# A change to a kernel

A Trainium2 kernel in raw Bass. Each change is traced through the code before it is run; then its result is given, and at the end why.

## The inputs

From the reference program:

~~~python
D_MODEL = 1024
BATCH = 1
SEQ = 512
DEPTH = 1
N_META = 16
D_MIX = D_MODEL
GLA_HEADS = 4
GLA_DK = D_MIX // 4 // GLA_HEADS
GLA_DV = D_MIX // 2 // GLA_HEADS
GLA_RANK = 16
GLA_TAU = 16.0
GLA_CHUNK = 64
GLA_PAD = GLA_CHUNK - N_META
SWA_HEADS = 8
SWA_KV_HEADS = 2
SWA_GROUP = SWA_HEADS // SWA_KV_HEADS
SWA_HD = D_MIX // 2 // SWA_HEADS
SWA_WINDOW = 128
SWA_BLOCK = 128
ROPE_DIM = SWA_HD // 4
ROPE_THETA = 500000.0
D_FF = 4 * D_MODEL
EPS = 1e-5
IN_SIZES = (GLA_HEADS * GLA_DK,
            GLA_HEADS * GLA_DK,
            GLA_HEADS * GLA_DV,
            GLA_HEADS * GLA_DV,
            GLA_RANK,
            SWA_HEADS * SWA_HD,
            SWA_KV_HEADS * SWA_HD,
            SWA_KV_HEADS * SWA_HD)
D_IN = sum(IN_SIZES)
CHUNK = 64
Q_BLOCK = 128
EPS_2 = 1e-6
DA_HEADS = 8
DA_HEAD_DIM = 64
DA_WIDTH = DA_HEADS * 2 * DA_HEAD_DIM
ROPE_THETA_2 = 10000.0
ML_HEADS = 4
ML_WIDTH = D_MODEL
ML_HEAD_DIM = ML_WIDTH // ML_HEADS
CONV_WIDTH = 4
D_FF_2 = 2816
def setup_inputs(seed=0):
    out = dict(first_inputs(seed))
    for name, value in second_inputs(seed + 1).items():
        if name != "x":
            out[name + "_2"] = value
    return out
def setup_inputs(seed=0):
    import zlib
    import numpy as np
    out = dict(_drawn_inputs(seed))
    spreads = {}
    factors = {'norm_mix_w': 2.874,
     'gla_norm_w': 5.855,
     'sinks': 64.0,
     'norm_ff_w': 3.049,
     'lambda_q1_2': 23.524,
     'lambda_k1_2': 64.0,
     'lambda_q2_2': 4.304,
     'lambda_k2_2': 2.802,
     'g_subln_2': 4.623,
     'conv_b_2': 8.0,
     'ml_skip_2': 8.0,
     'g_mlnorm_2': 7.05,
     'g_ff2_2': 3.032}
    for name, (base, spread) in spreads.items():
        noise = np.random.default_rng([zlib.crc32(name.encode()), seed]).standard_normal(out[name].shape)
        drawn = base * np.exp(spread * noise) if base else spread * noise
        out[name] = __import__('jax').numpy.asarray(drawn.astype(out[name].dtype))
    for name, factor in factors.items():
        out[name] = (out[name] * factor).astype(out[name].dtype)
    return out
~~~

## The kernel

This version passes the check below. Parts that the changes do not touch are left out, as marked.

~~~python
from contextlib import ExitStack
import numpy as np
import concourse.bass as bass
from concourse import mybir
F32 = mybir.dt.float32
F32R = mybir.dt.float32r
I32 = mybir.dt.int32
ALU = mybir.AluOpType
ACT = mybir.ActivationFunctionType
AX = mybir.AxisListType
P = 128
T = 512
META = 16
# ... lines 14 to 25 left out
MH, MHD = 4, 256
# ... lines 27 to 62 left out
def shape_constants():
# ... lines 64 to 78 left out
    rows = np.zeros((MH, MH, P), np.float32)
    for h in range(MH):
        rows[h, h] = 1
    out["c_rows"] = rows
# ... lines 83 to 98 left out
def build(nc, t, out):
    ctx = ExitStack()
    with ctx:
        def sb(name, shape, dt=F32):
            return ctx.enter_context(nc.sbuf_tensor(name, shape, dt))
        def sem(name):
            return ctx.enter_context(nc.semaphore(name))
        bank = [ctx.enter_context(nc.psum_tensor(f"bank{b}", [P, T], F32)) for b in range(8)]
        stage = sb("stage", [P, STAGES, 1024])
        whi = sb("whi", [P, SPLITS, 1024], F32R)
        wlo = sb("wlo", [P, SPLITS, 1024], F32R)
        H = sb("H", [P, KT, T])
        xhi = sb("xhi", [P, KT, T], F32R)
        xlo = sb("xlo", [P, KT, T], F32R)
        MW = 32
        msel = sb("msel", [P, META])
        sel1 = msel[:, 0:1]
        hidhi = sb("hidhi", [P, 2, T], F32R)
        hidlo = sb("hidlo", [P, 2, T], F32R)
        TILES = 43
        arena = sb("arena", [P, TILES * T])
        def tl(k, n=1):
            return arena[:, k * T:(k + n) * T]
        def tiles(k, n):
            return tl(k, n).rearrange("p (a t) -> p a t", a=n)
        ident = sb("ident", [P, P])
        ones = sb("ones", [P, P])
        rows4 = sb("rows4", [MH, MH, P])
        par = sb("par", [P, 196])
        mods = sb("mods", [P, 72])
        sc = sb("sc", [P, 64])
        small = sb("small", [P, 256])
        um = sb("um", [P, KT, MW])
        pcol, at = {}, 0
        for name in PARAMS:
            pcol[name] = at
            at += int(np.prod(t[name].shape)) // P
        assert at == 196 and pcol["b_ada_2"] == 124
        def pc(name, k=0):
            return par[:, pcol[name] + k:pcol[name] + k + 1]
        zero_col, one_col = sc[:, 0:1], sc[:, 1:2]
        silu_c = sc[:, 2:10]
        gscale = sc[:, 10:34]
        gate_half = sc[:, 34:50]
        lam = sc[:, 50:56]
        sinks = sb("sinks_b", [P, SH])
        eps = sb("eps", [P, 3])
# ... lines 146 to 152 stand in the diff
        chunk_hi, chunk_lo, chunk_done = sem("chunk_hi"), sem("chunk_lo"), sem("chunk_done")
        x_ready = sem("x_ready")
        hid_f32, hid_rounded, hid_ready = sem("hid_f32"), sem("hid_rounded"), sem("hid_ready")
        act_fn = sem("act_fn")
        acc_done, H_added = sem("acc_done"), sem("H_added")
        S = {}
        def s(name):
            if name not in S:
                S[name] = sem(name)
            return S[name]
        class Link:
            def __init__(self, eng, semaphore):
                self.eng, self.sem, self.n = eng, semaphore, 0
            def __call__(self, ins):
                self.n += 1
                ins.then_inc(self.sem, 1)
                self.eng.wait_ge(self.sem, self.n)
        def cols(w, c0, n=P):
            return w[:, c0:c0 + n].rearrange("(k p) n -> p k n", p=P)
        def source(c):
            if c < C_OUT1:
                name, c0 = IN1[c]
                if name == "sq":
                    return [(cols(t["w_in"][0], c0, 64), (0, 64)), (cols(t["w_in"][0], c0 + 256, 64), (64, 128))]
                return [(cols(t["w_in"][0], c0), (0, P))]
            if c < C_FF1:
# ... lines 179 to 211 left out
        gg = sb("gg", [P, 2, META + T])
# ... lines 213 to 235 left out
        tabs = sb("tabs", [P, 2, META + T])
# ... lines 237 to 254 left out
        lrT = sb("lrT", [RANK, META + T])
        T1 = tiles(4, 2)
        rot = tiles(26, 5)
        SW = [tl(k, 5)[:, 0:2176].rearrange("p (u k) -> p u k", u=8) for k in (0, 35)]
        PT = tl(5, 6).rearrange("p (u q) -> p u q", u=6)
        HEADS = [0, 4, 1, 5, 2, 6, 3, 7]
        def turns(b):
            return [(g, kb) for g in range(SKV) for kb in ((0, 1) if b else (1,))] + [(g, 2) for g in range(SKV)]
        turned = [0]
        for b in range(NB):
            turned.append(turned[-1] + len(turns(b)))
        keys_w = gg.rearrange("p a t -> p (a t)")[:, 0:NB * (META + P)]
        mx, nm, es, rs, rden = ([small[:, at:at + 8] for at in (8 * k, 192 + 8 * k)] for k in range(5))
        ssg, rsg = small[:, 40:56], small[:, 56:72]
        acc_ada = tl(0, 18)
        t_ada = tl(18, 2)
        st_ada = [tl(20 + 2 * i, 2) for i in range(3)]
        A, B, E = tiles(0, 8), tiles(8, 8), tiles(32, 8)
        C = tl(16, 8).rearrange("p (b v) -> p b v", b=NB)
        Ct = tiles(16, 8)
        Dt = tiles(24, 8)
        rot2 = [tiles(24, 4), tiles(28, 4), tiles(24, 4), tiles(34, 4)]
        tabs2 = tabs
        chunked = tl(42)
        ex = [[tl(24), tl(25)], [tl(26), tl(27)]]
        am = [tl(28), tl(29)]
        amT = [tl(30).rearrange("p (b q) -> p b q", b=NB), tl(31).rearrange("p (b q) -> p b q", b=NB)]
        oa = [gg[:, k, 0:T] for k in range(2)]
# ... lines 283 to 289 stand in the diff
        offs = [0, 512, 896, 1152]
        DVW = MH * MHD + 2
        d0 = 24 * T
        PTm = [arena[:, d0 + 1280 * m:d0 + 1280 * (m + 1)] for m in range(2)]
        Dv = [arena[:, b * DVW:(b + 1) * DVW] for b in range(NB - 1)] + [arena[:, d0 + 2560:d0 + 2560 + DVW]]
        R4 = [arena[0:MH, at:at + T - J * P] for J, at in enumerate((3 * DVW, 3 * DVW + 512, d0 + 2560 + DVW, d0 + 2816 + DVW))]
        Wb = [tl(40), tl(41)]
        v_at = [0, MHD, MHD * 2 + 1, MHD * 3 + 1]
        den_at = [MHD, 0, MHD, 0]
        num_at = [0, 1, 0, 1]
        obuf = [tabs[:, :, 0:T], gg[:, :, 0:T]]
        grow, yss = tl(8, 2), small[:, 0:16]
        ybank = lambda i: (i + 4) % 8
        mbank = [6, 7, 4, 5]
        pa_of = [[0, 1], [2, 3], [4, 5], [6], [7]]
        pa_bank = [4, 5, 0, 1, 0, 1, 0, 3]
        hn = [[PTm[m][:, I * MHD:(I + 1) * MHD] for I in range(NB)] for m in range(2)]
        cT, em = small[:, 80:112], small[:, 112:128]
        rowst = small[0:MH, 128:160]
        lst, cmx, carry, Gd = rowst[:, 0:4], rowst[:, 4:8], rowst[:, 8:12], rowst[:, 12:28]
        dcol, rcol, ssm, rrc = small[:, 160:168], small[:, 168:176], small[:, 176:184], small[:, 184:192]
        amx, anm = small[:, 0:4], small[:, 4:8]
        asum, ar = small[:, 8:12], small[:, 12:16]
        ass_, ars = small[:, 16:24], small[:, 24:32]
        block = ctx.enter_context(nc.Block())
        @block.sync
        def _(sp):
# ... lines 317 to 319 left out
            def load(c):
# ... lines 321 to 323 left out
                for src, at in parts:
                    dst = stage[:, c % STAGES, :].rearrange("p (k n) -> p k n", k=src.shape[1] if at is None else KT)
                    if at is not None:
                        dst = dst[at[0], at[1], :] if C_OUT1 <= c < C_FF1 else dst[:, :, at[0]:at[1]]
# ... lines 328 to 379 left out
        def _(act):
# ... lines 381 to 395 left out
            def split_hi(n, kt, src, shift=0.0):
# ... lines 397 to 400 left out
                else:
                    ins = A_(xhi[:, kt, :], src, ACT.Identity, bias=shift)
# ... lines 403 to 411 left out
            def norm(k, first=0):
# ... lines 413 to 422 left out
                A_(std4, bank[7][:, 0:NB], ACT.Sqrt, scale=1.0 / D, bias=e).then_inc(s("std_ready"), 1)
# ... lines 424 to 434 left out
            A_(std5, ss5, ACT.Sqrt, scale=1.0 / D, bias=eps[:, 0:1]).then_inc(s("std_ready"), 1)
# ... lines 436 to 446 left out
            A_(wsq, wsq, ACT.Sqrt, bias=eps[:, 1:2])
# ... lines 448 to 465 left out
            def soft_gate():
                act.wait_ge(s("z_ready"), 1)
                for j in range(2):
                    A_(T1[:, j, :], bank[5 + j][:, :], ACT.Abs, bias=pc("b_gate", j))
                    link(A_(e1m[:, j, :], bank[7][:, j * META:(j + 1) * META], ACT.Abs, bias=pc("b_gate", j)))
                A_(T1, T1, ACT.Exp, scale=-1.0)
                link(A_(e1m, e1m, ACT.Exp, scale=-1.0))
                A_(T1, T1, ACT.Ln, bias=1.0)
                A_(e1m, e1m, ACT.Ln, bias=1.0).then_inc(s("softplus"), 1)
# ... lines 475 to 575 left out
            def sw_exp(b):
# ... lines 577 to 580 left out
                for u in range(SH):
                    link(A_(SW[m][:, u, k0:], SW[m][:, u, k0:], ACT.Exp, bias=nm[m][:, u:u + 1], accum_out=rs[m][:, u:u + 1]))
# ... lines 583 to 644 left out
            def own_std():
                act.wait_ge(s("sq_used"), STD_NO[2] - 1)
                A_(std4, bank[7][:, 0:NB], ACT.Sqrt, scale=1.0 / D, bias=eps[:, 0:1]).then_inc(s("std_ready"), 1)
# ... lines 648 to 713 left out
            for i in range(UNITS + 1):
                if i < UNITS:
# ... lines 716 to 718 left out
                    for c in range(2):
                        p = 2 * (i % 2) + c
                        ins = A_(ex[i % 2][c][:, 0:N], ex[i % 2][c][:, 0:N], ACT.Exp, bias=anm[:, p:p + 1], accum_out=asum[:, p:p + 1])
# ... lines 722 to 735 left out
            for kt in range(KT + 1):
                if kt < KT:
                    act.wait_ge(s("conv" if kt % 2 else "conv_even"), kt // 2 + 1)
                    A_(E[:, kt, :], E[:, kt, :], ACT.Silu).then_inc(s("xc_ready"), 1)
                if kt:
                    act.wait_ge(s("xc_ready"), kt)
                    split_hi(5, kt - 1, E[:, kt - 1, :])
            for m in range(3):
                if m == 2:
                    act.wait_ge(s("xm_in"), 16)
                    for kt in range(KT):
                        split_hi(6, kt, Dt[:, kt, :])
                for pair in range(2):
                    c = C_QKV + 2 * m + pair
                    hi(c + AHEAD)
                    for q in range(4):
                        if q < 3:
                            act.wait_ge(s("qkv_done"), 3 * (c - C_QKV) + q + 1)
                        else:
                            act.wait_ge(chunk_done, c + 1)
                        A_((Ct, B, Dt)[m][:, 4 * pair + q, :], bank[q][:, :], ACT.Copy).then_inc(s("qkv_out"), 1)
                    if c == C_QKV:
                        group_squares(7)
                    if c == C_QKV + 1:
                        group_out(7)
# ... lines 761 to 774 stand in the diff
                b, second = divmod(i, 2)
                heads = Dv[b][:, second * T:second * T + 2 * (MHD + 1)].rearrange("p (h v) -> p h v", h=2)[:, :, second:second + MHD]
                if second:
                    A_(Dv[b].rearrange("p (i v) -> p i v", i=2)[:, :, MHD:MHD + 1], ones[:, 0:2].unsqueeze(2), ACT.Copy)
                A_(heads, bank[i % 4][:, :].rearrange("p (h v) -> p h v", h=2), ACT.Copy).then_inc(s("vt_out"), 1)
            def pa_evac(n):
                hi(C_PA + n + AHEAD)
                act.wait_ge(chunk_done, C_PA + n + 1)
                if n:
                    act.wait_ge(s("pa_spilled"), 16 * n)
                A_(pa_st, bank[pa_bank[n]][:, :], ACT.Copy).then_inc(s("pa_out"), 1)
            act.wait_ge(s("rows_ready"), 1)
            for n in pa_of[0]:
                pa_evac(n)
            act.wait_ge(s("cT_ready"), 1)
            A_(em, cT[:, 16:32], ACT.Exp).then_inc(s("em_ready"), 1)
            def weights(h):
                for J in range(NB):
                    i = h * NB + J
                    act.wait_ge(s("wexp_in"), i + 1)
                    if i >= 2:
                        act.wait_ge(s("pm_ready"), i - 1)
                    N = T - J * P
                    A_(Wb[i % 2][:, 0:N], bank[i % 2][:, 0:N], ACT.Exp, bias=cT[:, 4 * J + h:4 * J + h + 1]).then_inc(s("wb_ready"), 1)
            for m in range(2):
                act.wait_ge(s(f"spilled{m}"), 8 * len(SIDE))
            weights(0)
            for h in range(MH):
                if h + 1 < MH:
# ... lines 804 to 811 left out
                if h == MH - 1:
                    act.wait_ge(s("yb_ready"), MH - 1)
# ... lines 814 to 822 left out
            act.wait_ge(s("yb_ready"), MH)
# ... lines 824 to 850 left out
            A_(yss[:, 0:4], yss[:, 0:4], ACT.Sqrt, scale=1.0 / D, bias=eps[:, 1:2]).then_inc(s("ystd"), 1)
        @block.tensor
        def _(pe):
            mm = nc.tensor.matmul
            def three(out, sh, sl, mh, ml, start, stop, **kw):
                mm(out, sh, mh, start=start, stop=False, **kw)
                mm(out, sh, ml, start=False, stop=False, **kw)
                return mm(out, sl, mh, start=False, stop=stop, **kw)
# ... lines 859 to 891 left out
            def norm(k, free):
                for semaphore, value in free:
                    pe.wait_ge(semaphore, value)
                for n, x in enumerate([sq_sum] + sq):
                    pe.wait_ge(*(s("sq_ready"), 8 * SUM_NO[k] + 6 + n) if n else (s("sq_summed"), 5 * SUM_NO[k] + 5))
                    for b in range(NB):
                        ins = mm(bank[7][:, b:b + 1], x[:, b * P:(b + 1) * P], ones[:, 0:1],
                                 start=(n == 0 and b == 0), stop=(n == 2), skip_group_check=True)
                ins.then_inc(s("sq_used"), 1)
            def idle_products(n, b=3):
                for _ in range(n):
                    mm(bank[b][:, 0:P], ones[:, :], ones[:, :], start=True, stop=True)
            def spread(k):
                for b in range(NB):
                    pe.wait_ge(s("diag_ready"), NB * (STD_NO[k] - 2) + b + 1)
                    ins = mm(bank[6][:, b * P:(b + 1) * P], ones[:, :], diag[:, b * P:(b + 1) * P], start=True, stop=True)
# ... lines 908 to 915 left out
                    ins = nc.tensor.transpose(bank[kt % 4][:, b * P:(b + 1) * P], xrow[b][:, kt * P:(kt + 1) * P], ident[:, :])
                ins.then_inc(s("xt_done"), 1)
            pe.wait_ge(s("par_loaded"), 16 * len(PARAMS))
            nc.tensor.transpose(bank[7][:, 0:124], tl(10)[0:124, 0:P], ident[0:124, 0:124])
            nc.tensor.transpose(bank[7][:, 124:196], tl(11)[0:72, 0:P], ident[0:72, 0:72]).then_inc(s("xt_done"), 1)
            def turn_rows(kt):
                for b in range(NB):
                    ins = nc.tensor.transpose(bank[4 + kt % 4][:, b * P:(b + 1) * P], xnorm[b][:, kt * P:(kt + 1) * P], ident[:, :])
                ins.then_inc(s("xt_done"), 1)
            pe.wait_ge(s("consts"), 1)
            idle_products(8, 6)
            pe.wait_ge(s("xt_out"), PAR_OUT + NB)
            for kt in range(4):
                turn_rows(kt)
            pe.wait_ge(s("xt_out"), PAR_OUT + NB + 1)
            pe.wait_ge(s("start_copied"), 3)
            for kt in range(KT):
                ins = nc.tensor.transpose(bank[3][:, kt * META:(kt + 1) * META], mnorm[:, kt * P:(kt + 1) * P], ident[0:META, 0:META])
            ins.then_inc(s("xt_done"), 1)
            def project_turning(c, out):
                wait_split(c)
                for kt in range(KT):
                    pe.wait_ge(x_ready, kt + 1)
                    if kt + 4 < KT:
                        turn_rows(kt + 4)
                    ins = three(out, *w(c, kt), xhi[:, kt, :], xlo[:, kt, :], kt == 0, kt == KT - 1)
# ... lines 942 to 948 stand in the diff
                pe.wait_ge(s("meta_out"), 2)
                for j in range(2):
                    ins = mm(bank[7][:, j * META:(j + 1) * META], g[j], lrT[:, 0:META], start=True, stop=True)
                ins.then_inc(s("z_ready"), 1)
            def meta_parts(c):
                c0, n = META_AFTER[c]
                if c == 0:
                    pe.wait_ge(s("um_ready"), 2)
                else:
                    pe.wait_ge(s("meta_out"), {2: 2, 6: 4, 13: 6, 15: 7}[c])
                col, N = {0: (256, RANK), 2: (0, 256), 6: (256, 256), 13: (0, 256), 15: (256, 256)}[c]
                for half in range(2):
                    for x in (whi, wlo):
                        for g in range(4):
                            kt = 4 * half + g
                            v = (x[:, 0, kt * P:kt * P + N] if n == 1 else
                                 x[:, c0 % SPLITS:c0 % SPLITS + 2, kt * P:(kt + 1) * P]).bitcast(F32)
                            ins = mm(bank[3][32 * g:32 * g + 32, col:col + N], um[:, kt, :], v,
                                     start=(half == 0 and x is whi), stop=(half == 1 and x is wlo), skip_group_check=True)
                return ins
            def meta_sums(n):
                pe.wait_ge(s("meta_out"), (1, 3, 5, 8)[n - 1])
                if n == 1:
                    ins = mm(bank[3][0:RANK, 272:288], mp_lr, msel[:, :], start=True, stop=True)
                elif n == 2:
                    for j in range(2):
                        ins = mm(bank[3][:, j * META:(j + 1) * META], mp_gk[:, j * P:(j + 1) * P], msel[:, :], start=True, stop=True)
                elif n == 3:
                    mm(bank[3][:, 384:384 + META], mp_s[:, 0:P], msel[:, :], start=True, stop=True)
                    ins = mm(bank[3][0:META, 256:384], msel[:, :], mp_s[:, P:2 * P], start=True, stop=True)
                else:
                    ins = mm(bank[3][0:META, :], msel[:, :], mp_gv, start=True, stop=True)
                ins.then_inc(s("meta_sum"), 1)
            def level(n):
# ... lines 983 to 990 left out
                for c in range(NB):
                    for h in range(GH):
                        r0, j, t0 = 64 * (h % 2), h // 2, c * P
                        col = ((c % 2) * 2 + j) * P
                        ins = mm(bank[4 + 2 * (h % 2) + c // 2][:, col:col + P], k[r0:r0 + 64, j, t0:t0 + P],
# ... lines 996 to 1007 left out
            def state_parts():
                meta_sums(4)
                pe.wait_ge(s("kt_out"), 1)
                for n in (1, 2, 3, 0):
                    if n == 0:
                        pe.wait_ge(s("meta_out"), 9)
                    for j in range(2):
                        k, v = (kdmT[:, j * P:(j + 1) * P], vm) if n == 0 else (kdT[:, n - 1, j * P:(j + 1) * P], gv[:, n - 1, :])
                        ins = mm(bank[4 + n][:, j * 256:(j + 1) * 256], k, v[:, j * 256:(j + 1) * 256], start=True, stop=True)
                ins.then_inc(s("st_done"), 1)
            def linear_out():
                pe.wait_ge(s("st_ready"), 1)
                for c in range(NB):
                    for j in range(2):
                        mm(bank[4 + c][:, j * 256:(j + 1) * 256], T1[:, j, c * P:(c + 1) * P], state[:, c, j, :],
                           start=(j == 0), stop=False, skip_group_check=True)
                    for h in range(GH):
                        ins = mm(bank[4 + c][:, h * P:(h + 1) * P], AT[:, c, h, :], gv[:, c, h * P:(h + 1) * P],
# ... lines 1026 to 1060 left out
            def sw_scores(b):
                for n, h in enumerate(HEADS):
# ... lines 1063 to 1067 left out
                    k0, at = P if b == 0 else 0, META + (b - 1) * (META + P)
                    mm(out[:, k0:272], q, keys_w[r0:r0 + 64, at + k0:at + 272], start=True, stop=True).then_inc(s("sw_s"), 1)
# ... lines 1070 to 1080 left out
            for b in range(NB):
# ... lines 1082 to 1084 left out
                for n, (g, kb) in enumerate(turns(b)):
# ... lines 1086 to 1088 left out
                    out, k0, rows = bank[4 + i % 2], (0, P + META, P)[kb], (P, P, META)[kb]
                    for x in range(4):
                        ins = nc.tensor.transpose(out[0:rows, x * P:(x + 1) * P], SW[b % 2][:, 4 * g + x, k0:k0 + rows], ident[:, :])
# ... lines 1092 to 1097 left out
                for kb in ((0, 1, 2) if b else (1, 2)):
                    for g in range(SKV):
# ... lines 1100 to 1102 left out
                        ins = mm(bank[6 + b % 2][64 * g:64 * g + 64, :], v, pt, start=(kb == (0 if b else 1)), stop=(kb == 2))
# ... lines 1104 to 1150 left out
            def ada(q0, q1):
                pe.wait_ge(s("ada_acc"), q1 // 8)
                for q in range(q0, q1):
                    g, r = q % 4, q // 4
                    ins = mm(bank[4][32 * g:32 * g + 32, 0:P], comb[:, 31 - r:63 - r], acc_ada[:, q * P:(q + 1) * P],
# ... lines 1156 to 1160 left out
            def own_parts():
                for n in range(KT):
                    pe.wait_ge(s("own_ready"), n + 1)
                    g = n % 4
                    ins = mm(bank[4][32 * g:32 * g + 32, :], ones[:, 0:32], sq_own[n], start=(n < 4), stop=(n >= 4),
                             skip_group_check=True)
                ins.then_inc(s("col_sums"), 1)
            def own_total():
                pe.wait_ge(s("own_out"), 1)
                for b in range(NB):
                    ins = mm(bank[7][:, b:b + 1], own_sums[:, b * P:(b + 1) * P], sel1, start=True, stop=True)
# ... lines 1172 to 1209 left out
            def scores(i):
# ... lines 1211 to 1215 left out
                for c in range(2):
                    r = slice(64 * c, 64 * c + 64)
                    mm(bank[2 * c + i % 2][:, 0:(b + 1) * P], A[r, h, b * P:(b + 1) * P], B[r, h, 0:(b + 1) * P],
# ... lines 1219 to 1226 left out
            def av(i):
# ... lines 1228 to 1231 left out
                for kb in range(b + 1):
                    ins = mm(bank[5][:, (h % 4) * P:(h % 4 + 1) * P], amT[i % 2][:, kb, :], C[:, kb, h * P:(h + 1) * P],
# ... lines 1234 to 1262 left out
            def gate_logits(m):
                for i in range(8):
                    rows = 32 * (i % 4)
                    ins = mm(bank[7][rows:rows + 8, :], wif[:, 8 * m + i, :], (Ct, B, Dt)[m][:, i, :],
                             start=(m == 0 and i < 4), stop=(m == 2 and i >= 4), skip_group_check=True)
                return ins
            for k in range(6):
                m, pair = divmod(k, 2)
                c = C_QKV + k
                wait_split(c)
                for q in range(4):
                    head, e = 2 * pair + q // 2, q % 2
                    if k:
                        pe.wait_ge(s("qkv_out"), 4 * k + q - 3)
                    for kt in range(2):
                        if k % 4 == 0 or m == 0 or m == 2:
                            pe.wait_ge(x_ready, 8 * (5 if m < 2 else 6) + 2 * head + kt + 1)
                        col = (2 * (q // 2) + kt) * MHD + e * P
                        ins = three(bank[q][:, :], whi[:, c % SPLITS, col:col + P], wlo[:, c % SPLITS, col:col + P],
                                    xhi[:, 2 * head + kt, :], xlo[:, 2 * head + kt, :], kt == 0, kt == 1)
                    ins.then_inc(chunk_done if q == 3 else s("qkv_done"), 1)
                if k == 1:
                    group_turn(7)
                if k == 3:
                    pe.wait_ge(s("ya_out"), 8)
                    pe.wait_ge(s("qkv_out"), 16)
                    gate_logits(0)
                    gate_logits(1)
            pe.wait_ge(s("qkv_out"), 24)
# ... lines 1292 to 1304 stand in the diff
                nc.tensor.transpose(bank[6][:, 4 * J:4 * J + 4], c4[:, J * P:(J + 1) * P], ident[0:MH, 0:MH])
                ins = nc.tensor.transpose(bank[6][:, 16 + 4 * J:20 + 4 * J], f4[:, J * P:(J + 1) * P], ident[0:MH, 0:MH])
            ins.then_inc(s("cT_done"), 1)
            def pb_part(n, part):
                wait_split(C_PB + n)
                for kt in part:
                    if n == 0:
                        pe.wait_ge(x_ready, 8 * 8 + kt + 1)
                    ins = three(bank[n][:, :], *w(C_PB + n, kt), xhi[:, kt, :], xlo[:, kt, :], kt == 0, kt == KT - 1)
                if kt == KT - 1:
                    ins.then_inc(chunk_done, 1)
            def head_scores(h):
                for J in range(NB):
                    i, N = h * NB + J, T - J * P
                    if i >= 2:
                        pe.wait_ge(s("wb_ready"), i - 1)
                    if J < 2 and h >= 2:
                        pe.wait_ge(s("pa_out"), sum(len(x) for x in pa_of[:h]))
                    mm(bank[i % 2][:, 0:N], rows4[:, h, :], R4[J], start=True, stop=False)
                    mm(bank[i % 2][:, 0:P], ident[:, :], after[:, :], start=False, stop=True).then_inc(s("wexp_in"), 1)
                    if i >= 2:
                        pe.wait_ge(s("pm_ready"), i - 1)
                    for e in range(2):
                        ins = mm(bank[2 + i % 2][:, 0:N], B[:, 2 * h + e, J * P:(J + 1) * P], Ct[:, 2 * h + e, J * P:T],
                                 start=(e == 0), stop=(e == 1))
                    ins.then_inc(s("kq_done"), 1)
# ... lines 1331 to 1333 left out
            for h in range(MH):
# ... lines 1335 to 1338 left out
                for I in range(NB):
# ... lines 1340 to 1342 left out
                    for J in range(I + 1):
                        pt = PTm[h % 2][:, offs[J] + (I - J) * P:offs[J] + (I - J + 1) * P]
                        ins = mm(out[:, 0:MHD + 1], pt, Dv[J][:, v_at[h]:v_at[h] + MHD + 1], start=(J == 0), stop=(J == I))
                ins.then_inc(s("num_done"), 1)
                if h + 1 < MH:
                    head_scores(h + 1)
                pe.wait_ge(s("wb_ready"), min(h + 2, MH) * NB)
                if h == MH - 1:
                    pe.wait_ge(s("pa_out"), KT - 1)
                for n in pa_of[h + 1]:
                    pa_chunk(n)
                if h == MH - 1:
# ... lines 1355 to 1390 left out
        def _(dve):
            V = nc.vector
            link = Link(dve, s("dve_link"))
            def lo(c, static=None):
# ... lines 1395 to 1402 left out
                V.tensor_tensor(wlo[:, static % SPLITS, :], stage[:, static % STAGES, :],
                                whi[:, static % SPLITS, :].bitcast(F32), ALU.subtract).then_inc(chunk_lo, 1)
            def split_lo(n, kt, src, shift=None):
                dve.wait_ge(s("x_rounded"), 8 * n + kt + 1)
                if shift is None:
                    ins = V.tensor_tensor(xlo[:, kt, :], src, xhi[:, kt, :].bitcast(F32), ALU.subtract)
                else:
                    ins = V.scalar_tensor_tensor(out=xlo[:, kt, :], in0=src, scalar=shift, in1=xhi[:, kt, :].bitcast(F32),
                                                 op0=ALU.add, op1=ALU.subtract)
# ... lines 1412 to 1444 left out
            link(V.memset(comb[:, 31:32], 1.0))
            V.memset(sc[:, 1:2], 1.0).then_inc(s("consts"), 1)
            for kt in range(5):
                dve.wait_ge(s("xt_done"), kt + 1)
                V.tensor_copy(H[:, kt, :], bank[kt % 4][:, :]).then_inc(s("xt_out"), 1)
            dve.wait_ge(s("xt_done"), PAR_T)
            V.tensor_copy(par[:, :], bank[7][:, 0:196]).then_inc(s("xt_out"), 1)
            dve.wait_ge(s("std_ready"), STD_NO[0])
            link(V.reciprocal(rstd5, std5))
            for b in range(NB):
                V.tensor_scalar(xnorm[b], xrow[b], rstd5[:, b:b + 1], None, ALU.mult).then_inc(s("xt_out"), 1)
            V.tensor_scalar(mnorm, mrow, rstd5[0:META, NB:NB + 1], None, ALU.mult).then_inc(s("xt_out"), 1)
            lo(0)
            for kt in range(KT):
                dve.wait_ge(s("x_rounded"), kt + 1)
                V.scalar_tensor_tensor(out=xlo[:, kt, :], in0=bank[4 + kt % 4][:, :], scalar=pc("norm_mix_w", kt),
                                       in1=xhi[:, kt, :].bitcast(F32), op0=ALU.mult, op1=ALU.subtract).then_inc(x_ready, 1)
                if kt in (1, 3):
                    lo(1 + kt // 2)
            fw = par[:, pcol["final_norm_w"]:pcol["final_norm_w"] + KT]
            V.tensor_tensor(wsq, fw, fw, ALU.mult)
            dve.wait_ge(s("xt_done"), META_T)
            g = par[:, pcol["norm_mix_w"]:pcol["norm_mix_w"] + KT]
            V.tensor_tensor(um[:, :, 0:META], bank[3][:, 0:P].rearrange("p (k t) -> p k t", k=KT),
                            g.unsqueeze(2).to_broadcast([P, KT, META]), ALU.mult).then_inc(s("um_ready"), 1)
# ... lines 1470 to 1476 stand in the diff
                link(V.tensor_tensor_reduce(junk, v[:, 0:64], v[:, 64:128], 1.0, 0.0, ALU.mult, ALU.add, lam[:, j:j + 1]))
            V.tensor_copy(junk[:, 0:1], sc[:, 1:2]).then_inc(s("lam_sums"), 1)
            dve.wait_ge(s("lam_exp"), 1)
            link(V.tensor_scalar(lam[:, 4:5], lam[:, 2:3], lam[:, 3:4], LAMBDA_INIT, ALU.subtract, ALU.add))
            link(V.tensor_scalar(lam[:, 5:6], lam[:, 4:5], -1.0, None, ALU.mult))
            link(V.memset(AT, 0.0))
            link(V.memset(tl(37, 4), 0.0))
            V.memset(rot, 0.0)
            link(V.memset(skmrot, 0.0))
            V.tensor_copy(sc[:, 60:61], sc[:, 1:2]).then_inc(s("rot_zero"), 1)
            def rotate(x, r, cos, sin):
                link(V.tensor_tensor(x, x, cos, ALU.mult))
                link(V.tensor_tensor(r, r, sin, ALU.mult))
                return V.tensor_tensor(x, x, r, ALU.add)
            bx = gg[:, :, META:]
            def halves(x, n):
                v = x.rearrange("p j (n w s) -> p j n w s", w=2, s=n)
                return v[:, :, :, 0, :], v[:, :, :, 1, :]
            def diff(lv):
                n = LEVELS[lv]
                if lv >= 2:
                    dve.wait_ge(s("ql_ready"), lv - 1)
                first, second = halves(bx, n)
                d1, d2 = halves(DE[lv % 2], n)
                r = first[:, :, :, n - 1:n].to_broadcast([P, 2, T // (2 * n), n])
                V.tensor_tensor(d1, r, first, ALU.subtract)
                V.tensor_tensor(d2, second, r, ALU.subtract).then_inc(s("diff_ready"), 1)
# ... lines 1504 to 1511 left out
            def gate_sums():
# ... lines 1513 to 1516 left out
                link(V.tensor_tensor(T1, gg[:, :, META:], T1, ALU.subtract))
                link(V.tensor_tensor(e1m, gg[:, :, 0:META], e1m, ALU.subtract))
# ... lines 1519 to 1534 left out
            def key_diffs():
                dve.wait_ge(s("ql_ready"), len(LEVELS) - 1)
                last = bx.rearrange("p j (c t) -> p j c t", c=NB)
                V.tensor_tensor(DE[1].rearrange("p j (c t) -> p j c t", c=NB),
                                last[:, :, :, P - 1:P].to_broadcast([P, 2, NB, P]), last, ALU.subtract)
                V.tensor_tensor(e1m, gg[:, :, META - 1:META].to_broadcast([P, 2, META]), gg[:, :, 0:META],
                                ALU.subtract).then_inc(s("kdiff_ready"), 1)
# ... lines 1542 to 1681 left out
            def ffn_group(g, base, per, gate, chunk, then_norm=None, before_hidden=None, before_adds=None):
# ... lines 1683 to 1686 left out
                for j in range(2):
# ... lines 1688 to 1699 left out
                    V.tensor_tensor(hidlo[:, j, :], hid_t[j], hidhi[:, j, :].bitcast(F32), ALU.subtract).then_inc(hid_ready, 1)
# ... lines 1701 to 1805 left out
                    lo(C_SIDE + i + AHEAD)
                if 1 <= i <= 4:
                    rotate2_key(3 + i)
                g, ph = divmod(i - 5, 4)
                if ph == 0 and 0 <= g < 7:
                    group_normalise(g)
                if i < UNITS:
                    dve.wait_ge(s("at_exp"), i + 1)
                    link(V.reciprocal(ar[:, p:p + 2], asum[:, p:p + 2]))
                    link(V.tensor_tensor(ar[:, p + 1:p + 2], ar[:, p + 1:p + 2], lam[:, 5:6], ALU.mult))
                    e0, e1 = (x[:, 0:N] for x in ex[i % 2])
                    link(V.tensor_scalar(e1, e1, ar[:, p + 1:p + 2], None, ALU.mult))
                    if i >= 2:
                        dve.wait_ge(s("at_t"), i - 1)
                    V.scalar_tensor_tensor(out=am[i % 2][:, 0:N], in0=e0, scalar=ar[:, p:p + 1], in1=e1,
                                           op0=ALU.mult, op1=ALU.add).then_inc(s("am_ready"), 1)
                if UNITS - KT < i <= UNITS and (i - (UNITS - KT) - 1) % 2:
                    conv(i - (UNITS - KT) - 1)
            for kt in range(KT):
                split_lo(5, kt, E[:, kt, :])
            for k in range(6):
                if k == 1:
                    group_normalise(7)
                if k == 4:
                    for kt in range(KT):
                        split_lo(6, kt, Dt[:, kt, :])
# ... lines 1832 to 1848 stand in the diff
            for I in range(NB - 1):
                link(V.tensor_scalar(carry[:, I + 1:I + 2], carry[:, I:I + 1], cmx[:, I:I + 1], lst[:, I:I + 1], ALU.max, ALU.add))
            for I in range(NB):
                blk = c4[:, I * P:(I + 1) * P]
                ins = V.tensor_tensor_scan(M4[:, I * P:(I + 1) * P], blk, blk, carry[:, I:I + 1], ALU.max, ALU.max)
            link(ins)
            link(V.scalar_tensor_tensor(out=f4, in0=b4, scalar=-1.0, in1=M4, op0=ALU.mult, op1=ALU.subtract))
            V.tensor_copy(sc[:, 56:57], sc[:, 1:2]).then_inc(s("rows_ready"), 1)
            dve.wait_ge(s("vt_done"), 8)
            dve.wait_ge(s("gates_done"), 1)
            for J in range(NB):
                for I in range(J, NB):
                    d = Gd[:, 4 * J + I:4 * J + I + 1]
                    if I == J + 1:
                        link(V.tensor_copy(d, lst[:, J:J + 1]))
                    elif I > J:
                        link(V.tensor_tensor(d, Gd[:, 4 * J + I - 1:4 * J + I], lst[:, I - 1:I], ALU.add))
                    ins = V.tensor_scalar(R4[J][:, (I - J) * P:(I - J + 1) * P], M4[:, I * P:(I + 1) * P], -1.0,
                                          0.0 if I == J else d, ALU.mult, ALU.add)
            ins.then_inc(s("R_ready"), 1)
            dve.wait_ge(s("cT_done"), 1)
            V.tensor_copy(cT, bank[6][:, 0:32]).then_inc(s("cT_ready"), 1)
            for n in pa_of[0]:
                lo(C_PA + n + AHEAD)
            dve.wait_ge(s("em_ready"), 1)
            def weigh(h):
# ... lines 1875 to 1881 left out
            for h in range(MH):
                if h + 1 < MH:
# ... lines 1884 to 1895 left out
                if h == MH - 1:
# ... lines 1897 to 1906 left out
                if h == MH - 1:
# ... lines 1908 to 1915 left out
                if h < MH - 1:
# ... lines 1917 to 1919 left out
            dve.wait_ge(s("yb_ready"), MH)
# ... lines 1921 to 1948 left out
                ffn_group(g, C_FFB, 6, lambda x: gate_half[:, 8 + x:9 + x], lambda j: (C_FFB + 6 * g + j + AHEAD,))
            dve.wait_ge(s("yss_ready"), 1)
            link(V.tensor_tensor(yss[:, 0:4], yss[:, 0:4], yss[:, 4:8], ALU.add))
            V.tensor_copy(yss[:, 8:9], yss[:, 0:1]).then_inc(s("ysum"), 1)
            dve.wait_ge(s("ystd"), 1)
            link(V.reciprocal(yss[:, 4:8], yss[:, 0:4]))
            dve.wait_ge(s("grow_in"), 16)
            for n in range(2 * NB):
                b, half = divmod(n, 2)
                V.scalar_tensor_tensor(out=tl(n), in0=bank[ybank(NB * half + b)][:, :], scalar=yss[:, 4 + b:5 + b],
                                       in1=grow[:, half * T:(half + 1) * T], op0=ALU.mult, op1=ALU.mult).then_inc(s("y_out"), 1)
        @block.gpsimd
        def _(pool):
            G = nc.gpsimd
            link = Link(pool, s("pool_link"))
            row = 0
            for name in PARAMS:
                rows = int(np.prod(t[name].shape)) // P
                src = t[name]
                while len(src.shape) > 1:
                    src = src.rearrange("a b -> (a b)") if len(src.shape) == 2 else src.rearrange("a b c -> (a b c)")
                src = src.rearrange("(r p) -> r p", p=P)
                dst = tl(10)[row:row + rows, 0:P] if name != "b_ada_2" else tl(11)[0:rows, 0:P]
                pool.dma_start(dst, src).then_inc(s("par_loaded"), 16)
                row += rows
            pool.dma_start(rows4[:, :, :], t["c_rows"]).then_inc(s("const_loaded"), 16)
# ... lines 1975 to 1981 stand in the diff
            pool.dma_start(window, t["c_window"]).then_inc(s("const_loaded"), 16)
            pool.dma_start(tabs[:, 0, :], t["c_cos1"]).then_inc(s("const_loaded"), 16)
            pool.dma_start(tabs[:, 1, :], t["c_sin1"]).then_inc(s("const_loaded"), 16)
            for j, name in enumerate(("lambda_q1_2", "lambda_k1_2", "lambda_q2_2", "lambda_k2_2")):
                pool.dma_start(tl(25)[:, 64 * j:64 * j + 64], t[name].to_broadcast([P, 64])).then_inc(s("const_loaded"), 16)
            pool.wait_ge(s("silu_c"), 1)
            pool.wait_ge(x_ready, 24)
            ring = [s(f"ada_in{i}") for i in range(3)]
            total = 9 * KT
            def load(n):
                m, kt = divmod(n, KT)
                pool.dma_start(st_ada[n % 3], t["w_ada_2"][0, kt * P:(kt + 1) * P, m * D:(m + 1) * D]).then_inc(ring[n % 3], 16)
            load(0)
            load(1)
            for n in range(total):
                m, kt = divmod(n, KT)
                if n == 6 * KT:
                    pool.wait_ge(s("mods_out"), 2)
                if n + 2 < total:
                    load(n + 2)
                pool.wait_ge(ring[n % 3], 16 * (n // 3 + 1))
                acc = acc_ada[:, m * D:(m + 1) * D]
                dst = acc if kt == 0 else t_ada
                link(G.tensor_scalar(dst, st_ada[n % 3], silu_c[:, kt:kt + 1], 0.0, ALU.mult, ALU.add))
                if kt:
                    G.tensor_tensor(acc, acc, t_ada, ALU.add).then_inc(s("ada_sum"), 1)
# ... lines 2008 to 2042 left out
            for h in range(MH):
                if h == MH - 1:
                    pool.wait_ge(s("kq_done"), MH * NB)
# ... lines 2046 to 2049 left out
                if h + 2 < MH:
                    load_o(h + 2)
            pool.wait_ge(s("pa_spilled"), 16 * KT)
            pool.wait_ge(s("hnT_done"), MH)
# ... lines 2054 to 2060 left out
_INS = ['x', 'meta_tokens', 'norm_mix_w', 'w_in', 'w_gate_up', 'b_gate', 'gla_norm_w', 'sinks', 'w_out', 'norm_ff_w',
        'w_ff1', 'w_ff2', 'final_norm_w', 'c_2', 'w_ada_2', 'b_ada_2', 'g_ff1_2', 'w1_gate_2', 'w1_up_2', 'w1_down_2',
        'g_mix_2', 'w_in_2', 'lambda_q1_2', 'lambda_k1_2', 'lambda_q2_2', 'lambda_k2_2', 'g_subln_2', 'conv_w_2',
        'conv_b_2', 'w_mq_2', 'w_mk_2', 'w_mv_2', 'w_if_2', 'b_if_2', 'ml_skip_2', 'g_mlnorm_2', 'w_proj_a_2',
# ... lines 2065 to 2079 left out
~~~

## The check

Each version is built for the chip and then run in the instruction-level simulator with its race detector on. The run must end, and the outputs must be finite and agree with the reference within bounds. A version can fail by a data race, a semaphore race, a deadlock, NaN or inf, wrong values, a read of memory that it has not written, or a refusal by the build. The simulator fills memory that was never written with NaN and refuses most reads of bytes that still belong to an earlier tile.

## Change 1, to the kernel above

~~~diff
--- before.py
+++ after.py
@@ -146,7 +146,7 @@
         inv_d_gain = sb("inv_d_gain", [P, 16])
         gain23, wsq = inv_d_gain[:, 0:8], inv_d_gain[:, 8:16]
         comb = sb("comb", [P, 63])
-        b_if = sb("b_if_c", [8, 1])
+        b_if = sb("b_if_c", [32 + MH, 1])
         wgu = sb("wgu", [RANK, 256])
         wif = sb("wif", [P, 24, 8])
         landed = [sem(f"landed{s}") for s in range(STAGES)]
@@ -283,7 +283,7 @@
         pa_st = tl(42)
         outst = [tl(40), tl(41)]
         after = sb("after", [P, P])
-        g8 = tl(42)[0:8, :]
+        g32 = tl(42)
         f4, b4 = tabs[0:MH, 0, 0:T], tabs[0:MH, 1, 0:T]
         c4, M4 = gg[0:MH, 0, 0:T], gg[0:MH, 1, 0:T]
         l4 = lrT[0:MH, 0:T]
@@ -761,14 +761,12 @@
             act.wait_ge(s("ya_out"), 8)
             for kt in range(KT):
                 split_hi(7, kt, A[:, kt, :])
-            act.wait_ge(s("g8_ready"), 1)
-            A_(g8, g8, ACT.Identity, bias=b_if[:, 0:1]).then_inc(s("g8_ready"), 1)
-            act.wait_ge(s("g8_ready"), 2)
-            act.dma_start(f4, g8[4:8, :]).then_inc(s("f4_in"), 16)
-            act.wait_ge(s("f4_in"), 16)
+            act.wait_ge(s("f4_in"), 1)
+            link(A_(f4, bank[6][32:32 + MH, :], ACT.Identity, bias=b_if[32:32 + MH, 0:1]))
             link(A_(l4, f4, ACT.Abs))
             link(A_(l4, l4, ACT.Exp, scale=-1.0))
             A_(l4, l4, ACT.Ln, bias=1.0).then_inc(s("f_softplus"), 1)
+            A_(c4, bank[6][0:MH, :], ACT.Identity, bias=b_if[0:MH, 0:1]).then_inc(s("f4_in"), 1)
             act.wait_ge(x_ready, 8 * 8)
             for i in range(8):
                 act.wait_ge(s("vt_done"), i + 1 if i < 6 else 8)
@@ -942,7 +940,7 @@
                 return ins
             def gate_low_rank():
                 pe.wait_ge(s("in1_out"), 1)
-                pe.wait_ge(s("const_loaded"), 16 * 13)
+                pe.wait_ge(s("const_loaded"), 16 * 14)
                 g = [wgu[:, j * P:(j + 1) * P] for j in range(2)]
                 for j in range(2):
                     mm(bank[5 + j][:, :], g[j], lrT[:, META:], start=True, stop=True)
@@ -1292,13 +1290,21 @@
             gate_logits(2).then_inc(s("gates_done"), 1)
             def pa_chunk(n):
                 project(C_PA + n, bank[pa_bank[n]][:, :], filling=7 if n == 0 else None).then_inc(chunk_done, 1)
-            pa_chunk(0)
-            for i in range(8):
+            def value_turn(i):
                 if i >= 4:
                     pe.wait_ge(s("vt_out"), i - 3)
                 for q in range(4):
                     ins = nc.tensor.transpose(bank[i % 4][:, q * P:(q + 1) * P], Dt[:, 4 * (i % 2) + q, (i // 2) * P:(i // 2 + 1) * P], ident[:, :])
                 ins.then_inc(s("vt_done"), 1)
+            for i in range(4):
+                value_turn(i)
+            pe.wait_ge(s("gate_rows"), 1)
+            for at in range(2):
+                ins = mm(bank[6][32 * at:32 * at + MH, :], msel[:, MH * at:MH * at + MH], g32, start=True, stop=True)
+            ins.then_inc(s("f4_in"), 1)
+            pa_chunk(0)
+            for i in range(4, 8):
+                value_turn(i)
             pa_chunk(1)
             pe.wait_ge(s("rows_ready"), 1)
             for J in range(NB):
@@ -1470,7 +1476,7 @@
             link(V.tensor_tensor(msel[:, :], ident[:, 0:META], ident[:, 32:32 + META], ALU.add))
             link(V.tensor_tensor(msel[:, :], msel[:, :], ident[:, 64:64 + META], ALU.add))
             V.tensor_tensor(msel[:, :], msel[:, :], ident[:, 96:96 + META], ALU.add).then_inc(s("um_ready"), 1)
-            dve.wait_ge(s("const_loaded"), 16 * 13)
+            dve.wait_ge(s("const_loaded"), 16 * 14)
             junk = tl(26)[:, 0:64]
             for j in range(2):
                 v = tl(25)[:, 128 * j:128 * j + 128]
@@ -1832,17 +1838,16 @@
                 lo(C_QKV + k + AHEAD)
             for kt in range(KT):
                 split_lo(7, kt, A[:, kt, :])
-            dve.wait_ge(s("gates_done"), 1)
-            link(V.tensor_copy(g8, bank[7][0:8, :]))
-            for rows in (32, 64):
-                link(V.tensor_tensor(g8, g8, bank[7][rows:rows + 8, :], ALU.add))
-            V.tensor_tensor(g8, g8, bank[7][96:104, :], ALU.add).then_inc(s("g8_ready"), 1)
+                if kt == 1:
+                    dve.wait_ge(s("gates_done"), 1)
+                    V.tensor_copy(g32, bank[7][:, :]).then_inc(s("gate_rows"), 1)
             dve.wait_ge(s("f_softplus"), 1)
             link(V.scalar_tensor_tensor(out=l4, in0=f4, scalar=0.0, in1=l4, op0=ALU.min, op1=ALU.subtract))
             for b in range(NB):
                 ins = V.tensor_tensor_scan(b4[:, b * P:(b + 1) * P], ones[0:MH, :], l4[:, b * P:(b + 1) * P], 0.0, ALU.mult, ALU.add)
             link(ins)
-            link(V.tensor_tensor(c4, g8[0:MH, :], b4, ALU.subtract))
+            dve.wait_ge(s("f4_in"), 2)
+            link(V.tensor_tensor(c4, c4, b4, ALU.subtract))
             V.tensor_copy(lst, b4[:, P - 1::P])
             V.tensor_reduce(cmx, c4.rearrange("h (b t) -> h b t", b=NB), AX.X, ALU.max)
             link(V.memset(carry[:, 0:1], 0.0))
@@ -1975,7 +1980,8 @@
             pool.dma_start(wgu[:, :], t["w_gate_up"][0]).then_inc(s("const_loaded"), 16)
             pool.dma_start(wif[:, :, :], t["w_if_2"][0].rearrange("m h (e p) g -> p (m h e) g", p=P)).then_inc(s("const_loaded"), 16)
             pool.dma_start(sinks[:, :], t["sinks"].to_broadcast([P, SH])).then_inc(s("const_loaded"), 16)
-            pool.dma_start(b_if[:, :], t["b_if_2"].rearrange("a g -> g a")).then_inc(s("const_loaded"), 16)
+            for at in range(2):
+                pool.dma_start(b_if[32 * at:32 * at + MH, :], t["b_if_2"][:, MH * at:MH * at + MH].rearrange("a g -> g a")).then_inc(s("const_loaded"), 16)
             for b in range(NB):
                 pool.wait_ge(s(f"x_loaded{b}"), 16)
             pool.dma_start(tl(22, 2).bitcast(I32).rearrange("p (l i) -> p l i", l=8), t["c_levels"]).then_inc(s("const_loaded"), 16)
~~~

### Trace

1. Hunks in order.
- `b_if` grows from [8,1] to [36,1].
- `g8 = tl(42)[0:8, :]` becomes `g32 = tl(42)`, all 128 partitions.
- ACT drops both `g8_ready` waits and the DMA into `f4`. It reads `bank[6][32:36]` into `f4` and `bank[6][0:4]` into `c4`, with `f4_in` waited at 1 and raised once.
- PE `const_loaded` 16*13 becomes 16*14.
- PE runs `value_turn` 0..3, a wait on `gate_rows`, two matmuls into bank 6, `pa_chunk(0)`, turns 4..7, then `pa_chunk(1)`.
- DVE `const_loaded` also becomes 16*14.
- DVE copies bank 7 into `g32` inside the split loop at kt == 1, waits `f4_in` 2, and forms `c4` in place.
- Pool loads `b_if` with two DMAs.

2. `b_if` and its count. The DMAs on `const_loaded` are rows4, wgu, wif, sinks, b_if, levels, window, cos, sin and four lambdas: 13 before, 14 now, total 224. Both printed full waits are 16*14 = 224. at=0 loads `b_if_2[:, 0:4]` into partitions 0..3, and at=1 loads `[:, 4:8]` into 32..35. Only those rows are read, so rows 4..31 staying unwritten is harmless. Is ACT's read ordered after the DMAs? DVE passes 224 at the lambda work, long before it raises `gate_rows`. PE follows that and raises `f4_in`, on which ACT waits.

3. Contents of bank 7. `gate_logits` writes `bank[7][rows:rows + 8, :]` for rows 0, 32, 64, 96. The copy now reads `bank[7][:, :]`, so partitions 8..31 of each quadrant come from older work. Were they ever written? `turn_rows(3)` transposes into `bank[4 + 3]` for b = 0..3, columns 0..511, all 128 partitions. The start flags of `gate_logits` clear bits and not data, by the Trainium skill's PSUM page. The bytes are therefore written; the printed users of the bank leave finite numbers. Some later users of bank 7 are in omitted lines.

4. Do the stale rows reach the result? `msel` is built as `ident[:, 0:16]` plus the slices at 32, 64 and 96. Column j has ones at j, 32+j, 64+j, 96+j. at=0 uses columns 0..3 and sums the input-gate rows. at=1 uses columns 4..7 and sums rows 4..7, 36..39, 68..71, 100..103, the forget rows. Old DVE code added the same four groups. Every stale row meets a zero weight, and finite times zero adds nothing. `msel` has its own buffer, and no printed line changes it after `um_ready`.

5. Matmul legality. Stationary [128,4], moving [128,512], both F32; each output is [4,512] fp32, one bank. Output starts at 0 and 32, legal column tiles. Each has `start=True` in its own quadrant, so neither clears the other's bits. ACT then reads PSUM from partition 32 with the bias also at 32 and writes SBUF at 0; the old DVE code moved rows 32, 64 and 96 down to 0 likewise, but for ACT the Trainium skill states no bar and no explicit permission. Start partitions are all multiples of 32.

6. Bank 6 ownership. Before the new matmuls, PE has passed `ya_out` 8 and `qkv_out` 24, which closes the group 7 output, whose bank is in omitted lines. After them, PE next touches bank 6 in the `cT` transposes, after `rows_ready`. DVE raises that after `f4_in` 2, which needs ACT's `c4` read, and `f_softplus`, which follows ACT's `f4` read. `pa_chunk(0)` and `(1)` use banks 4 and 5, so no engine meets ACT in bank 6.

7. `f4_in` as a shared semaphore. PE's second matmul raises 0 to 1. ACT waits for 1, and ACT's own increment comes later in its stream, so only PE can meet that wait. DVE waits for 2, the sum of both. One matmul increment covers both matmuls, since matmuls complete in program order. The old DMA increment of 16 on the same name is gone. `g8_ready` disappears and `gate_rows` appears, so the number of semaphores does not rise.

8. `tl(42)`. It is `chunked`, then `g32`, then `pa_st`. The copy follows `gates_done`, behind group 7 on PE and, through `qkv_out` 24, on ACT. `pa_evac` overwrites it only after `rows_ready`, which depends on `f4_in`, hence on the matmuls that read `g32`. The readers of `chunked` are in omitted lines; rows 0..7 were already overwritten at that point in the old order.

9. `f4` and `c4` writes. `f4` is in `tabs`; DVE rotation reads come before `gate_rows`. `c4` is `gg[0:4, 0, 0:T]`, formerly attention storage `oa[0]`. PE's reads in the group turns precede its `f4_in`, DVE's normalise precedes `gate_rows`, and ACT's squares for group 7 come earlier on ACT with `qkv_out` and PE between. `f4` is linked before `Abs`, so it has landed before `f_softplus` rises. DVE's in-place subtract follows `f4_in` 2 and is linked before the reduce.

10. Deadlock by hand. ACT finishes 24 `qkv_out`, then `split_hi(7, ...)`. PE raises `gates_done` without needing split 7. DVE does kt 0 and 1, passes `gates_done`, copies, and goes on to kt 2..7. PE does turns 0..3 into banks 0..3, free since `qkv_out` 24, with no wait, then passes `gate_rows`. ACT gets `f4_in` 1, raises `f_softplus` and `f4_in` 2, waits `x_ready` 64 from DVE, and evacuates turns 0..3. PE's turn 4 needs `vt_out` 1, turn 7 needs 4. ACT at i = 6 waits `vt_done` 8, which PE can reach with `vt_out` 4. The chain closes.

11. Does moving `pa_chunk(0)` behind four turns expose anything? Turns read `Dt`, finished at `qkv_out` 24. ACT's writes to `Dv[0]`, which overlay `A`, still wait on `x_ready` 64, so split reads are over. `Dv[3]` overlays `Dt` and waits for `vt_done` 8. What does `filling=7` do? If it put idle products into bank 3, turn 3's data would now be at risk; if it meant bank 7, the old DVE reads would already have collided. The body of `project` is left out; the value 7 matches the split index, as `8 * 8 + kt + 1` does in `pb_part`, but this is not proved.

12. Weighing. No fault is established on the printed lines. The riskiest new access is the full read of bank 7, closed by `turn_rows(3)` having written it and by the zeros of `msel`. The residual risks are the hidden body of `project` and the hidden users of banks 6 and 7. The forecast is a pass.

Verdict before the run: it passes the check (chance of passing: 80 in 100).

### Result

The version passed the check. It also gave the right result on a Trainium2 chip.

## Why change 1 passed

A near version failed with a semaphore race:

~~~text
SemaphoreRace: DVE (I-9584) waits for semaphore $218 const_loaded >= 208, which can be met by Pool (I-12392) (incremented it to 16), Pool (I-12393) (incremented it to 32), Pool (I-12394) (incremented it to 48), Pool (I-12395) (incremented it to 64), Pool (I-12396) (incremented it to 80), Pool (I-12397) (incremented it to 96), Pool (I-12402) (incremented it to 112), Pool (I-12403) (incremented it to 128), Pool (I-12404) (incremented it to 144), Pool (I-12405) (incremented it to 160), Pool (I-12406) (incremented it to 176), Pool (I-12407) (incremented it to 192), Pool (I-12408) (incremented it to 208) and also by Pool (I-12393) (incremented it to 32), Pool (I-12394) (incremented it to 48), Poo [cut]
~~~

From that version to this one:

~~~diff
--- before.py
+++ after.py
@@ -941,5 +941,5 @@
             def gate_low_rank():
                 pe.wait_ge(s("in1_out"), 1)
-                pe.wait_ge(s("const_loaded"), 16 * 13)
+                pe.wait_ge(s("const_loaded"), 16 * 14)
                 g = [wgu[:, j * P:(j + 1) * P] for j in range(2)]
                 for j in range(2):
@@ -1477,5 +1477,5 @@
             link(V.tensor_tensor(msel[:, :], msel[:, :], ident[:, 64:64 + META], ALU.add))
             V.tensor_tensor(msel[:, :], msel[:, :], ident[:, 96:96 + META], ALU.add).then_inc(s("um_ready"), 1)
-            dve.wait_ge(s("const_loaded"), 16 * 13)
+            dve.wait_ge(s("const_loaded"), 16 * 14)
             junk = tl(26)[:, 0:64]
             for j in range(2):
~~~

The version holds because the number of DMAs raising `const_loaded` and the two printed waits moved together. The change turns the single `b_if` load into a loop of two, each with `.then_inc(s("const_loaded"), 16)`. The total goes from 13 DMAs, 208, to 14 DMAs, 224. Both `pe.wait_ge(s("const_loaded"), 16 * 14)` and `dve.wait_ge(s("const_loaded"), 16 * 14)` ask for the full total, so every DMA must have landed.

The near version kept `16 * 13` at both places. Its message names the DVE wait, `const_loaded >= 208`, and lists the first thirteen increments as one set that can meet it, then a second set that begins without the first DMA; the rest is cut. With fourteen unordered increments of 16, any thirteen reach 208. The missing one may be a lambda load into `tl(25)`, which DVE reads next. The DMA skill page supports this: nothing orders DMAs across the 16 engines, and only the full count shows that all data landed. The PE wait had the same defect, though the message names only DVE.

The new gate path also closes: `gates_done` leads from PE to DVE, `gate_rows` from DVE back to PE, `f4_in` 1 from PE to ACT and `f4_in` 2 from ACT to DVE, and `msel` gives zero weight to rows outside the four groups.

The trace in hindsight. Step 2 decided it: thirteen DMAs become fourteen, 16*14 = 224, and both printed waits match. It did not say what a wait of 208 would allow.

Steps 3, 6, 8 and 9 rested partly on left-out lines, and step 11 left `filling=7` open. Step 5 left open an ACT read starting at partition 32 with output at 0. The pass, in the simulator and on the chip, shows that the operand form is accepted and that these doubts caused no fault in those runs; what `filling=7` does is still not shown.

To carry over. When a change splits one DMA into several on a shared semaphore, recount every increment and raise each wait meant to cover them all to the new full total, since a smaller value can be met by different subsets.
